# A change to a kernel

A Trainium2 kernel in raw Bass. Each change is traced through the code before it is run; then its result is given, and at the end why.

## The inputs

From the reference program:

~~~python
D_MODEL = 1024
BATCH = 1
SEQ = 1024
DEPTH = 1
DEC_BATCH = 1
DEC_SEQ = 32
PAST_LEN = 1024
CHUNK = 64
EPS = 1e-6
D_CONV = D_MODEL
CONV_W = 3
N_HEADS = 8
HEAD_DIM = 64
V_DIM = 2 * HEAD_DIM
QK_WIDTH = N_HEADS * 2 * HEAD_DIM
ATTN_WIDTH = N_HEADS * V_DIM
ROPE_THETA = 10000.0
Q_BLOCK = 128
IN_SPLITS = [D_CONV, 2 * D_CONV, 3 * D_CONV,
             3 * D_CONV + QK_WIDTH,
             3 * D_CONV + 2 * QK_WIDTH,
             3 * D_CONV + 2 * QK_WIDTH + ATTN_WIDTH]
IN_WIDTH = 3 * D_CONV + 2 * QK_WIDTH + ATTN_WIDTH + 2 * D_MODEL
N_KEYS = 128
N_EXPERTS = N_KEYS * N_KEYS
PEER_HEADS = 8
PEER_TOPK = 16
D_KEY = 256
PEER_BLOCK = 128
kernel_name = 'hybrid_conv_diffattn_peer_stream_step'
_drawn_inputs = setup_inputs
def setup_inputs(seed: int = 0) -> dict:
    key = jax.random.key(seed)
    ks = jax.random.split(key, 24)
    L = DEPTH
    nrm = lambda k, shape, scale: jax.random.normal(k, shape, jnp.float32) * scale
    return {
        'x_prompt': nrm(ks[0], (BATCH, SEQ, D_MODEL), 1.0),
        'x_sample': nrm(ks[1], (DEC_BATCH, DEC_SEQ, D_MODEL), 1.0),
        'cache_k': nrm(ks[2], (L, DEC_BATCH, PAST_LEN, N_HEADS, 2, HEAD_DIM), 1.0),
        'cache_v': nrm(ks[3], (L, DEC_BATCH, PAST_LEN, N_HEADS, V_DIM), 1.0),
        'state_conv': nrm(ks[4], (L, DEC_BATCH, CONV_W - 1, D_CONV), 1.0),
        'norm1_g': 1.0 + nrm(ks[5], (L, D_MODEL), 0.02),
        'w_in': nrm(ks[6], (L, D_MODEL, IN_WIDTH), D_MODEL ** -0.5),
        'b_gate': nrm(ks[7], (L, 2, D_MODEL), 0.02),
        'conv_w': nrm(ks[8], (L, CONV_W, D_CONV), CONV_W ** -0.5),
        'q_norm_g': 1.0 + nrm(ks[9], (L, HEAD_DIM), 0.02),
        'k_norm_g': 1.0 + nrm(ks[10], (L, HEAD_DIM), 0.02),
        'lam_q1': nrm(ks[11], (L, HEAD_DIM), 0.1),
        'lam_k1': nrm(ks[12], (L, HEAD_DIM), 0.1),
        'lam_q2': nrm(ks[13], (L, HEAD_DIM), 0.1),
        'lam_k2': nrm(ks[14], (L, HEAD_DIM), 0.1),
        'subln_g': 1.0 + nrm(ks[15], (L, V_DIM), 0.02),
        'w_conv_out': nrm(ks[16], (L, D_CONV, D_MODEL), D_CONV ** -0.5),
        'w_attn_out': nrm(ks[17], (L, ATTN_WIDTH, D_MODEL), ATTN_WIDTH ** -0.5),
        'w_o': nrm(ks[18], (L, D_MODEL, D_MODEL), D_MODEL ** -0.5),
        'norm2_g': 1.0 + nrm(ks[19], (L, D_MODEL), 0.02),
        'peer_wq': nrm(ks[20], (L, D_MODEL, PEER_HEADS * D_KEY), D_MODEL ** -0.5),
        'peer_q_g': 1.0 + nrm(ks[21], (L, D_KEY), 0.02),
        'peer_subkeys': nrm(ks[22], (L, 2, N_KEYS, D_KEY // 2), (D_KEY // 2) ** -0.5),
        'peer_u': nrm(jax.random.fold_in(ks[23], 0), (L, N_EXPERTS, D_MODEL), D_MODEL ** -0.5),
        'peer_v': nrm(jax.random.fold_in(ks[23], 1), (L, N_EXPERTS, D_MODEL), PEER_HEADS ** -0.5),
    }
def setup_inputs(seed=0):
    import zlib
    import numpy as np
    out = dict(_drawn_inputs(seed))
    spreads = {}
    factors = {'b_gate': 4.938, 'q_norm_g': 3.45, 'subln_g': 9.822, 'norm2_g': 4.022, 'peer_q_g': 11.8}
    for name, (base, spread) in spreads.items():
        noise = np.random.default_rng([zlib.crc32(name.encode()), seed]).standard_normal(out[name].shape)
        drawn = base * np.exp(spread * noise) if base else spread * noise
        out[name] = __import__('jax').numpy.asarray(drawn.astype(out[name].dtype))
    for name, factor in factors.items():
        out[name] = (out[name] * factor).astype(out[name].dtype)
    return out
~~~

## The kernel

This version passes the check below. Parts that the changes do not touch are left out, as marked.

~~~python
from contextlib import ExitStack
import numpy as np
import concourse.bass as bass
from concourse import mybir
F32 = mybir.dt.float32
U32 = mybir.dt.uint32
ALU = mybir.AluOpType
ACT = mybir.ActivationFunctionType
AX = mybir.AxisListType
ds = bass.ds
P = 128
D = 1024
DC = D // P
SEQ, DEC = 1024, 32
ROWS = SEQ + DEC
NT = SEQ // P
PAST = 1024
HEADS = 8
HD = 64
VD = 128
GROUPS = 4
GW = 2 * VD
CHUNK = 64
EPS = 1e-6
# ... lines 25 to 27 left out
PART = ROWS // 3
QCOL, KCOL, VCOL = 3 * D, 4 * D, 5 * D
GACOL, GBCOL = 6 * D, 7 * D
TOPK = 16
NKEYS = 128
PH = 8
PQ = 2048
SLOTS = PH * TOPK
RING = 7
WRING = 5
QUAD = 4
# ... lines 39 to 46 stand in the diff
def hold(eng, sem, value, passed):
    eng.wait_ge(sem, value)
    if not isinstance(value, int):
        eng.sem_inc(passed, 1)
def semaphores(ctx, nc, block, names):
    return {n: ctx.enter_context(nc.semaphore(f"{block}_{n}")) for n in names.split()}
def parts(tensor, first, n, width):
    return tensor[:, first:first + n * width].rearrange("p (n w) -> p n w", n=n)
def group_cols(a, col):
    return a[:, ds(col, GW)].rearrange("(c p) n -> p c n", p=P)
def build_norm1(nc, A, keep):
    with ExitStack() as ctx:
        def sb(name, shape, dt=F32):
            return ctx.enter_context(nc.sbuf_tensor("n1_" + name, shape, dt))
# ... lines 61 to 77 left out
        ps = [ctx.enter_context(nc.psum_tensor(f"n1_ps{b}", [P, 2, 512], F32)) for b in range(2)]
# ... lines 79 to 81 left out
        def _(sp):
# ... lines 83 to 97 left out
            def load(t, b, src):
                hold(sp, s["xn_done"], t + 1, s["passed_sp"])
                sp.dma_start(xt[:rows_of(t), b, :], src).then_inc(x_in[b], 16)
# ... lines 101 to 110 left out
        def _(act):
# ... lines 112 to 116 left out
            def keep_turned(t, b):
                n = rows_of(t)
                hold(act, s["tr_done"], t + 3, s["passed_act"])
                nc.scalar.copy(keep["xnT"][:, 0:4, ds(t * P, n)],
                               ps[b][:, 0, :].rearrange("p (c r) -> p c r", c=4)[:, :, 0:n]).then_inc(s["cpa"], 1)
# ... lines 122 to 131 left out
        def _(pool):
            ident = keep["ident"]
            nc.gpsimd.memset(ident[:], 0.0)
            nc.gpsimd.memset(keep["mhalf"][:], -0.5)
# ... lines 136 to 138 left out
            def rsqrt(t, b):
                hold(pool, s["sq_done"], t + 1, s["passed_pool"])
                nc.gpsimd.tensor_scalar(rr[:, b:b + 1], ss[:, b:b + 1], EPS, None, ALU.add)
                pool.drain()
                nc.gpsimd.tensor_tensor(rr[:, b:b + 1], rr[:, b:b + 1], keep["mhalf"][:, 0:1],
                                        ALU.pow).then_inc(s["r_done"], 1)
# ... lines 145 to 149 left out
        def _(dve):
# ... lines 151 to 158 left out
            def keep_turned(t, b):
                n = rows_of(t)
                hold(dve, s["tr_done"], t + 3, s["passed_dve"])
                nc.vector.tensor_copy(keep["xnT"][:, 4:8, ds(t * P, n)],
                                      ps[b][:, 1, :].rearrange("p (c r) -> p c r", c=4)[:, :, 0:n]).then_inc(s["cpd"], 1)
# ... lines 164 to 171 left out
            for k, (ta, tb) in enumerate(((keep["qa"], keep["qb"]), (keep["ka"], keep["kb"]))):
# ... lines 173 to 180 left out
            nc.vector.tensor_reduce(lamd[:], lamp[:], AX.X, ALU.add).then_inc(s["lam_d"], 1)
# ... lines 182 to 184 left out
            nc.vector.tensor_scalar(keep["neglam"][:], keep["neglam"][:], -LAM0, None, ALU.add)
        @block.tensor
        def _(pe):
            pe.sem_inc(s["tr_done"], 2)
            pe.wait_ge(s["ident_done"], 1)
            def tile(t, b):
# ... lines 191 to 194 left out
                for c in range(DC):
                    o = ps[b][:, c // 4, (c % 4) * P:(c % 4) * P + n]
                    last = nc.tensor.transpose(o, xn[:n, b, c * P:(c + 1) * P], keep["ident"][:n, :n])
                last.then_inc(s["tr_done"], 1)
# ... lines 199 to 202 left out
def build_attention(nc, A, keep):
    NU = 2 * (NT + 1)
    with ExitStack() as ctx:
        def sb(name, shape, dt=F32):
            return ctx.enter_context(nc.sbuf_tensor("at_" + name, shape, dt))
        s = semaphores(ctx, nc, "at", "w_in0 w_in1 w_in2 kc_in vc_in pj_done evq evv sq_done ss_done rr_done "
# ... lines 209 to 250 left out
        S = ctx.enter_context(nc.psum_tensor("at_S", [P, 4, 512], F32))
        B = [ctx.enter_context(nc.psum_tensor(f"at_B{k}", [P, 512], F32)) for k in range(4)]
        T = B[0:2]
        O = [B[2][:, 0:GW], B[2][:, GW:2 * GW]]
        F = B[3]
# ... lines 256 to 271 left out
        def _(sp):
# ... lines 273 to 344 left out
        def _(pe):
            def cached_keys(g):
                pe.wait_ge(s["kc_in"], 16 * (g + 1))
                for m in range(4):
                    pe.wait_ge(s["kct_cp"], 4 * g + m + 1)
                    for k in range(4):
                        last = nc.tensor.transpose(S[:, 2 + m % 2, k * P:(k + 1) * P],
                                                   kc[:, 4 * (m % 2) + k, (m // 2) * P:(m // 2 + 1) * P], ident[:])
                    last.then_inc(s["kct_done"], 1)
            def project(g, u):
# ... lines 355 to 363 left out
                for c in range(DC):
                    last = nc.tensor.matmul(B[u % 4][:n, 0:GW], xnT[:, c, t * P:t * P + n], w[kind][:, c, :],
                                            start=(c == 0), stop=(c == DC - 1))
                last.then_inc(s["pj_done"], 1)
            def turn(g, u):
# ... lines 369 to 372 left out
                for h in range(2):
                    src = qf[:n, u % 4, h * P:(h + 1) * P] if kind == 0 else kf[:n, t, h * P:(h + 1) * P]
                    last = nc.tensor.transpose(S[:, u % 2, h * P:h * P + n], src, ident[:n, :n])
                last.then_inc(s["tr_done"], 1)
            def score(g, i, components=(0, 1)):
                h, t = divmod(i, NT + 1)
                n, nk = rows_of(t), keys(t)
                for c in components:
# ... lines 381 to 391 left out
                    for k, keys_ap in parts:
                        last = nc.tensor.matmul(o[:, k:k + keys_ap.shape[1]], q, keys_ap, start=True, stop=True)
                    last.then_inc(s["sc_done"], 1)
            def turn_weights(g, i):
# ... lines 396 to 402 left out
                for k in range(blocks):
                    m = min(P, nk - k * P)
                    o = T[0][:m, k * DEC:(k + 1) * DEC] if t == NT else T[k // 4][:, (k % 4) * P:(k % 4 + 1) * P]
                    last = nc.tensor.transpose(o, p[:n, i % 2, 0, k * P:k * P + m], ident[:n, :n])
                    if k == min(3, blocks - 1) and t < NT or t == NT and k == blocks - 1:
                        last.then_inc(s["at_a"], 1)
                    elif k == blocks - 1:
                        last.then_inc(s["at_d"], 1)
# ... lines 411 to 414 left out
            def weigh(g, i):
# ... lines 416 to 422 left out
                for k in range(blocks):
# ... lines 424 to 429 left out
                    last = nc.tensor.matmul(O[i % 2][:n, 0:VD], a, v, start=(k == 0), stop=(k == blocks - 1))
                last.then_inc(s["pv_done"], 1)
            def conv_unit(g, i, halfway=None):
# ... lines 433 to 443 left out
                for c in range(DC):
                    if halfway and c == DC // 2:
                        halfway()
                    last = nc.tensor.matmul(F[:, 0:PART], wf[m % 2][:, c, :], xnT[:, c, part * PART:(part + 1) * PART],
                                            start=(c == 0), stop=(c == DC - 1))
                last.then_inc(s["f_done"], 1)
# ... lines 450 to 485 left out
        def _(act):
# ... lines 487 to 507 left out
            def exps(g, i, components=(0, 1)):
                t = i % (NT + 1)
                n, nk = rows_of(t), keys(t)
                for c in components:
                    act.wait_ge(s["mx_done"], 2 * NU * g + 2 * i + c + 1)
                    nc.scalar.activation(p[:n, i % 2, c, 0:nk], scores(c, t, n)[:, 0:nk], ACT.Exp, scale=QKS,
                                         bias=nb[:n, i % 2, c:c + 1],
                                         accum_out=Z[:n, i % 2, c:c + 1]).then_inc(s["ex_done"], 1)
            def keep_weights(g, i):
# ... lines 517 to 519 left out
                if t == NT:
                    last = PAST // P * DEC
                    nc.scalar.copy(aT[:, i % 2, 0:last], T[0][:, 0:last])
                    nc.scalar.copy(aT[:DEC, i % 2, last:cols], T[0][:DEC, last:cols]).then_inc(s["tc_a"], 1)
# ... lines 524 to 544 left out
            with act.Fori(0, GROUPS) as g:
# ... lines 546 to 556 left out
                exps(g, 0)
                for i in range(NU):
                    before_sample = i % (NT + 1) == NT - 1
                    if i + 1 < NU:
                        exps(g, i + 1, (0,) if before_sample else (0, 1))
# ... lines 562 to 565 left out
                    if before_sample:
                        exps(g, i + 1, (1,))
# ... lines 568 to 570 left out
        def _(pool):
            def rsqrt(dst, src, done):
                nc.gpsimd.tensor_scalar(dst, src, EPS, None, ALU.add)
                pool.drain()
                nc.gpsimd.tensor_tensor(dst, dst, keep["mhalf"][:dst.shape[0], 0:dst.shape[1]],
                                        ALU.pow).then_inc(done, 1)
# ... lines 577 to 591 left out
        def _(dve):
            def segs(ap):
                return ap.rearrange("p (a d) -> p a d", d=HD)
            def mean_square(g, u):
                n = rows_of(u % (NT + 1))
                dve.wait_ge(s["sq_done"], NU * g + u + 1)
                nc.vector.tensor_reduce(ss[:n, u % 2, :], segs(sq[:n, u % 2, :]), AX.X, ALU.add).then_inc(s["ss_done"], 1)
            def rotate(g, u):
# ... lines 600 to 602 left out
                ta, tb = ((keep["qa"], keep["qb"]), (keep["ka"], keep["kb"]))[kind]
# ... lines 604 to 622 left out
                nc.vector.tensor_tensor(dst, t1[:n, :], t2[:n, :], ALU.add).then_inc(s["qf_done"], 1)
# ... lines 624 to 636 left out
            def difference(g, i):
# ... lines 638 to 646 left out
                nc.vector.scalar_tensor_tensor(out=p[:n, i % 2, 0, 0:nk], in0=p[:n, i % 2, 0, 0:nk],
                                               scalar=rz[:n, 0:1], in1=p[:n, i % 2, 1, 0:nk],
                                               op0=ALU.mult, op1=ALU.add).then_inc(s["a_done"], 1)
# ... lines 650 to 662 left out
            def conv_step(g, i):
                half, (kind, part) = i // 9, divmod(i % 9, 3)
                cc = g * 2 + half
                if kind == 1:
# ... lines 667 to 670 left out
                    for (zp, up), (_, cp) in zip(part_pieces(F, U[:, 2:], part, 2), part_pieces(F, C, part, 0)):
                        last = nc.vector.tensor_tensor(up, zp, cp, ALU.mult)
                    last.then_inc(s["u_done"], 1)
                elif kind == 2:
                    if part == 0:
# ... lines 676 to 678 left out
                        for j in (1, 2):
                            dve.drain()
                            nc.vector.scalar_tensor_tensor(out=Y[:], in0=U[:, j:j + m], scalar=cw[:, j, ds(cc, 1)],
                                                           in1=Y[:], op0=ALU.mult, op1=ALU.add)
# ... lines 683 to 689 left out
                    for (zp, yp), (_, op) in zip(part_pieces(F, Y, part, 2), part_pieces(F, cvr[:, half, :], part, 0)):
                        last = nc.vector.tensor_tensor(op, zp, yp, ALU.mult)
                    last.then_inc(s["y_done"], 1)
# ... lines 693 to 723 left out
def plan(rb):
    n = BLOCKS[rb][1]
    first, ahead, rate, gap = PLAN[rb]
    at, ends = first * (ahead if first < 0 else rate), []
    def slot_of(at):
        return at / (ahead if at < 0 else rate)
    for j in range(MID):
        if j == 40:
            at += gap * rate
            ends.append(slot_of(at))
            at += gap * rate
        at += 6 * 512 if 32 <= j < 40 else 8 * n + (3 * 256 if j >= 40 else 0)
        ends.append(slot_of(at))
    return ends[:40] + ends[41:], ends[40]
def low_block(keep, slot):
    return keep["low"][:, slot * D:(slot + 1) * D]
def advance(steps, k):
    while steps[0] <= k:
        steps[0] = next(steps[1], SLOTS * (NT + 2))
def started(steps):
    return [next(steps), steps]
def build_tail(nc, A, keep):
    with ExitStack() as ctx:
        def sb(name, shape, dt=F32):
            return ctx.enter_context(nc.sbuf_tensor("tl_" + name, shape, dt))
        s = semaphores(ctx, nc, "tl", "consts gain setup xn_in cv_in o_in x_in x1_out xs_out z_done a_used d_used mix_done "
                       "x_done sq_done se_done r_done xn_done xt_done xtc qt_done sm_done sc_cp sc_out qss_done rq_done "
# ... lines 751 to 753 left out
        landed = [ctx.enter_context(nc.semaphore(f"tl_landed{k}")) for k in range(RING)]
# ... lines 755 to 757 left out
        LAST = NT * SLOTS + DEC
        PASSES = len(BLOCKS)
        ringx = sb("ringx", [P, (RING - 4) * 2 * D])
        ring = [parts(keep["mix"] if k < 4 else ringx, k % 4 * 2 * D, 2, D) for k in range(RING)]
# ... lines 762 to 767 left out
        X = sb("X", [P, 3, D])
# ... lines 769 to 782 left out
        qss = sb("qss", [P, 3 * PH])
        rq = sb("rq", [P, (NT + 1) * PH])
# ... lines 785 to 803 left out
        hg = sb("hg", [P, TOPK])
        hw = sb("hw", [P, TOPK])
        dg = sb("dg", [P, DIAGS, P])
        ps = ctx.enter_context(nc.psum_tensor("tl_ps", [P, 8, 512], F32))
        acc = ps[:, 0:2, :].rearrange("p a b -> p (a b)")
        ident = keep["ident"]
        block = ctx.enter_context(nc.Block())
        def rows_in(ap, t):
            return ap[t * P:t * P + rows_of(t), :]
        def x_rows(t):
# ... lines 814 to 823 stand in the diff
        def _(sp):
            def load_mid(m):
                if m >= WRING:
                    sp.wait_ge(s["z_done"], m - WRING + 1)
                sp.dma_start(low_block(keep, m % WRING), A["wall"][m % MID]).then_inc(l_in[m % WRING], 16)
            def load_merge(rb):
                col, n, _ = BLOCKS[rb]
                if rb:
                    sp.wait_ge(s["z_done"], MID * rb)
                    sp.wait_ge(s["sm_done"], 16 * rb)
                for dst, src, done in ((cvT, "cv_t", "cv_in"), (oT, "o_t", "o_in")):
                    sp.dma_start(dst[:, :, 0:n], A[src].rearrange("(c p) r -> p c r", p=P)[:, :, col:col + n]).then_inc(s[done], 16)
            def load_xn(rb):
                col, n, _ = BLOCKS[rb]
                if rb > 1:
                    sp.wait_ge(s["z_done"], MID * (rb - 1) + 32)
# ... lines 840 to 856 left out
            for rb in range(PASSES):
                tiles = BLOCKS[rb][2]
                for m in range(MID):
                    if m == 45:
                        for i, t in enumerate(tiles):
                            sp.wait_ge(s["x_done"], 3 * rb + i + 1)
                            sp.dma_start(rows_in(A["x1"], t), X[:rows_of(t), i, :]).then_inc(s["x1_out"], 16)
                        for i, t in enumerate(tiles):
                            sp.wait_ge(s["xn_done"], 3 * rb + i + 1)
                            sp.dma_start(rows_in(A["xs"], t), X[:rows_of(t), i, :]).then_inc(s["xs_out"], 16)
                    if rb * MID + m >= WRING:
                        load_mid(rb * MID + m)
                    if rb and m == 2:
                        load_merge(rb)
                    if m == 54 and rb + 1 < PASSES:
# ... lines 872 to 878 left out
        def _(pool):
            nc.gpsimd.memset(ones[:], 1.0)
            nc.gpsimd.memset(ssx[:], 1.0)
            nc.gpsimd.memset(qss[:], 1.0)
# ... lines 883 to 889 left out
                nc.gpsimd.affine_select(out=sel[:], in_=sel[:], compare_op=ALU.not_equal, fill=1.0, base=-DEC * q,
                                        pattern=[[-1, DEC]], channel_multiplier=1)
                pool.drain()
            pool.sem_inc(s["sel_done"], 1)
            def middle(rb):
                ends, turn = plan(rb)
                tiles = BLOCKS[rb][2]
                for i, t in enumerate(tiles):
                    n = rows_of(t)
# ... lines 899 to 916 stand in the diff
                                   A["sc"][t, u % 2 * 2:u % 2 * 2 + 2, :, :].rearrange("q p n -> p q n")).then_inc(sc_in[u % 2], 16)
            def gather(q):
                t, k = divmod(q, SLOTS)
                if k % 64 == 0:
                    pool.wait_ge(s["idx_ready"], 2 * t + k // 64 + 1 if t < NT else NU + 1)
                if q >= RING:
                    if npe(q + 1 - RING) > npe(q - RING):
                        pool.wait_ge(s["used_pe"], npe(q + 1 - RING))
                    else:
                        pool.wait_ge(s["used_dve"], ndve(q + 1 - RING))
# ... lines 927 to 942 stand in the diff
                pe.wait_ge(l_in[b % WRING], 16 * (b // WRING + 1))
            def middle(rb):
                col, n, tiles = BLOCKS[rb]
                base, ab, db = MID * rb, 32 * rb, 16 * rb
                ends, turn = plan(rb)
                src = (xn0 if rb == 0 else xnr, cvT, xn0 if rb == 0 else xnr, oT)
                def small(qb):
# ... lines 950 to 956 stand in the diff
                        at = i * PH + qb // 2
                        nc.tensor.matmul(ps[:, 7, at:at + 1], qsq[:, qb % 3, i * P:(i + 1) * P], ones[:],
                                         start=(qb == 0 and i == 0), stop=(qb % 2 == 1), skip_group_check=True)
                        last = nc.tensor.matmul(ps[:, 4 + i, qb % 4 * P:(qb % 4 + 1) * P], qT[:, qb % 3, i * P:(i + 1) * P],
                                                skT[:, qb % 2, :], start=True, stop=True)
                    last.then_inc(s["sm_done"], 1)
                for j in range(32):
                    cc, k = divmod(j, 4)
                    for c in range(DC):
                        yield ends[j] - (DC - 1 - c) * (ends[1] - ends[0]) / DC
# ... lines 967 to 975 left out
                                pe.wait_ge(s["cv_in" if k == 1 else "o_in"], 16 * (rb + 1))
                            landed_block(base + j)
                        w = low_block(keep, (base + j) % WRING).rearrange("p (c n) -> p c n", c=DC)
                        last = nc.tensor.matmul(ps[:, 2 + k, 0:n], w[:, c, :], src[k][:, c, 0:n], start=(c == 0), stop=(c == DC - 1))
                    last.then_inc(s["z_done"], 1)
                for c in range(DC):
                    for i, t in enumerate(tiles):
                        m = rows_of(t)
                        for h in range(2):
# ... lines 985 to 991 stand in the diff
                                                    low_block(keep, (base + 32 + c) % WRING)[:, h * 512:(h + 1) * 512],
                                                    start=(c == 0), stop=(c == DC - 1))
                    last.then_inc(s["z_done"], 1)
                for i, t in enumerate(tiles):
                    m = rows_of(t)
                    for h in range(2):
                        yield turn + i + h / 2
                        if h == 0:
                            pe.wait_ge(s["xn_done"], 3 * rb + i + 1)
                        for c in range(4 * h, 4 * h + 4):
                            last = nc.tensor.transpose(ps[:, 2 + 2 * i + h, c % 4 * P:c % 4 * P + m], X[:m, i, c * P:(c + 1) * P],
                                                       ident[:m, :m])
                    last.then_inc(s["xt_done"], 1)
                for qb in range(2 * PH):
                    for c in range(DC):
                        yield ends[40 + qb] - (DC - c) * (ends[41] - ends[40]) / (DC + 1)
                        if c == 0:
                            if qb == 0:
                                pe.wait_ge(s["xtc"], 3 * (rb + 1))
                            if qb >= 2:
                                pe.wait_ge(s["a_used"], ab + 16 + qb - 1)
                            landed_block(base + 40 + qb)
                        w = low_block(keep, (base + 40 + qb) % WRING).rearrange("p (c n) -> p c n", c=DC)
                        last = nc.tensor.matmul(ps[:, 2 + qb % 2, 0:n], w[:, c, :], xT[:, c, 0:n], start=(c == 0), stop=(c == DC - 1))
                    last.then_inc(s["z_done"], 1)
                    if qb:
                        yield ends[40 + qb]
                        small(qb - 1)
                yield ends[MID - 1] + 2
                small(2 * PH - 1)
            def weigh(q):
                t, k = divmod(q, SLOTS)
                pe.wait_ge(s["dg_done"], npe(q) + 1)
                if k == 0 and t:
                    pe.wait_ge(s["part_done"], t)
                final = SLOTS - 1 if t < NT else DEC - 1
                for h in range(2):
                    last = nc.tensor.matmul(acc[:, h * 512:(h + 1) * 512], dg[:, npe(q) % DIAGS, :],
# ... lines 1030 to 1038 stand in the diff
                if q >= 0 and not by_dve(q):
                    weigh(q)
            pe.wait_ge(s["sel_done"], 1)
            pe.wait_ge(s["acc_done"], NT + 1)
            for h in range(2):
                last = nc.tensor.matmul(ps[:DEC, 2 + h, :], sel[:], xb[:, 1, h * 512:(h + 1) * 512], start=True, stop=True)
            last.then_inc(s["fin_d"], 1)
        @block.scalar
        def _(act):
            def middle(rb):
                col, n, tiles = BLOCKS[rb]
                base, ab, db = MID * rb, 32 * rb, 16 * rb
                ends, turn = plan(rb)
                def spread(ap):
                    return ap.unsqueeze(1).to_broadcast([P, P // DEC, DEC])
                for cc in range(DC):
                    for k in range(2):
                        yield ends[4 * cc + 2 * k] + 2
# ... lines 1057 to 1061 left out
                        nc.scalar.activation(G[:, k, 0:n], ps[:, 2 + 2 * k, 0:n], ACT.Sigmoid, bias=bg[:, k, cc:cc + 1]).then_inc(s["a_used"], 1)
                for i, t in enumerate(tiles):
                    m = rows_of(t)
                    yield ends[39] + 3 + i
                    if rb and i == 0:
                        act.wait_ge(s["sc_out"], 192 * rb)
# ... lines 1068 to 1071 left out
                for i, t in enumerate(tiles):
                    m = rows_of(t)
                    yield turn + i + 2
                    act.wait_ge(s["xt_done"], 3 * rb + i + 1)
                    for h in range(2):
                        nc.scalar.copy(xT[:, 4 * h:4 * h + 4, i * P:i * P + m],
                                       ps[:, 2 + 2 * i + h, :].rearrange("p (c r) -> p c r", c=4)[:, :, 0:m])
                    act.drain().then_inc(s["xtc"], 1)
                def keep_scores(quad):
                    act.wait_ge(s["sm_done"], 16 * rb + 4 * quad + 4)
                    at = 4 * rb + quad
                    if at:
                        act.wait_ge(s["sc_out"], 48 * at)
                    for i in range(3):
                        nc.scalar.copy(stage[:, i, :], ps[:, 4 + i, :]).then_inc(s["sc_cp"], 1)
                    act.wait_ge(s["sc_cp"], 3 * (at + 1))
                    for i, t in enumerate(tiles):
                        act.dma_start(A["sc"][t, quad], stage[:, i, :]).then_inc(s["sc_out"], 16)
                for qb in range(2 * PH):
                    yield ends[40 + qb] + 2
                    act.wait_ge(s["z_done"], base + 40 + qb + 1)
                    if qb >= 3:
                        act.wait_ge(s["sm_done"], 16 * rb + qb - 2)
                    z = ps[:, 2 + qb % 2, :]
                    full = min(n, 2 * P) if n < 3 * P else n
                    nc.scalar.activation(qsq[:, qb % 3, 0:full], z[:, 0:full], ACT.Square, scale=256 ** -0.5)
                    nc.scalar.copy(qT[:, qb % 3, 0:full], z[:, 0:full])
                    if full < n:
                        nc.scalar.activation(qsq[:, qb % 3, full:].rearrange("p (a b) -> p a b", b=DEC), spread(z[:, full:n]),
                                             ACT.Square, scale=256 ** -0.5)
                        nc.scalar.copy(qT[:, qb % 3, full:].rearrange("p (a b) -> p a b", b=DEC), spread(z[:, full:n]))
                    act.drain().then_inc(s["qt_done"], 1)
                    act.sem_inc(s["a_used"], 1)
                    if qb % 4 == 1 and qb > 4:
                        yield ends[40 + qb] + 3
                        keep_scores(qb // 4 - 1)
                yield ends[MID - 1] + 5
                keep_scores(3)
            def exps():
                for u in range(NU):
                    yield unit_at(u, 12) + 1
                    act.wait_ge(s["gm_done"], u + 1)
                    nc.scalar.activation(best[:], best[:], ACT.Exp).then_inc(s["ge_done"], 1)
# ... lines 1115 to 1129 left out
                    nc.scalar.activation(dg[:, npe(q) % DIAGS, :], ident[:], ACT.Copy, scale=hw[:, j:j + 1]).then_inc(s["dg_done"], 1)
            def load_x1(t):
                act.wait_ge(s["x1_out"], 48 * (t // 3 + 1))
                act.dma_start(xa[:rows_of(t)], rows_in(A["x1"], t)).then_inc(s["xa_in"], 16)
            def load_row(t):
                act.wait_ge(s["xs_out"], 48 * (t // 3 + 1))
                if t < NT:
                    act.dma_start(xb[:, t % 2, :], rows_in(A["xs"], t)).then_inc(s["xb_in"], 16)
                else:
# ... lines 1139 to 1153 stand in the diff
                    load_row(t + 1)
                if k == 8 and t:
                    act.wait_ge(s["acc_done"], t)
                    act.dma_start(A["y_prompt"][0, (t - 1) * P:t * P, :], xa[:]).then_inc(s["y_out"], 16)
                if k == 20 and t:
                    act.wait_ge(s["y_out"], 16 * t)
                    load_x1(t)
                slot(q)
        @block.vector
        def _(dve):
            def head_first(u, h):
                half = u % 2
                if h == 0:
                    dve.wait_ge(sc_in[half], 16 * (u // 2 + 1))
                src = [sch[:, half, 2 * h + c, :] for c in range(2)]
                for c in range(2):
                    nc.vector.max(m16[:, c, 0:8], src[c])
                dve.drain()
                for c in range(2):
                    nc.vector.max_index(itop[:, h, c, 0:8], m16[:, c, 0:8], src[c])
                    nc.vector.match_replace(sw2[:, c, :], m16[:, c, 0:8], src[c], LOW)
                dve.drain()
            def head_second(h):
# ... lines 1177 to 1181 left out
                nc.vector.tensor_tensor(cand[:].rearrange("p (i j) -> p i j", i=TOPK),
                                        m16[:, 0, :].unsqueeze(2).to_broadcast([P, TOPK, TOPK]),
                                        m16[:, 1:2, :].to_broadcast([P, TOPK, TOPK]), ALU.add)
                dve.drain()
            def head_third(h):
                nc.vector.max(best[:, h, 0:8], cand[:])
                dve.drain()
                nc.vector.max_index(pick[:, h, 0:8], best[:, h, 0:8], cand[:])
                nc.vector.match_replace(cand2[:], best[:, h, 0:8], cand[:], LOW)
                dve.drain()
                nc.vector.max(best[:, h, 8:16], cand2[:])
                dve.drain()
                nc.vector.max_index(pick[:, h, 8:16], best[:, h, 8:16], cand2[:])
# ... lines 1195 to 1201 stand in the diff
                nc.vector.tensor_tensor(best[:], best[:], gs[:].unsqueeze(2).to_broadcast([P, 4, TOPK]), ALU.subtract)
                dve.drain()
                nc.vector.tensor_tensor(best[:], best[:], scale.unsqueeze(2).to_broadcast([P, 4, TOPK]),
                                        ALU.mult).then_inc(s["gm_done"], 1)
            def places():
                flat = pick[:].rearrange("p h k -> p (h k)")
                nc.vector.tensor_scalar(pk[:, 0, :], flat, 4, None, ALU.logical_shift_right)
                nc.vector.tensor_scalar(pk[:, 1, :], flat, TOPK - 1, None, ALU.bitwise_and)
                nc.vector.tensor_copy(itf[:], itop[:])
# ... lines 1211 to 1214 left out
            def keys_of(c):
# ... lines 1216 to 1221 left out
                nc.vector.tensor_reduce(e01[:, c], oh[:], AX.X, ALU.add)
                dve.drain()
            def weights_end(u):
                place, slots = u // 2 % 2, slice(u % 2 * 64, u % 2 * 64 + 64)
                nc.vector.scalar_tensor_tensor(out=idx[:, place, slots], in0=e01[:, 0].rearrange("p h k -> p (h k)"),
                                               scalar=float(NKEYS), in1=e01[:, 1].rearrange("p h k -> p (h k)"),
                                               op0=ALU.mult, op1=ALU.add)
                nc.vector.drain().then_inc(s["idx_ready"], 1)
                dve.wait_ge(s["ge_done"], u + 1)
                nc.vector.tensor_reduce(gs[:], best[:], AX.X, ALU.add)
# ... lines 1232 to 1237 left out
            def routing():
                for u in range(NU):
                    for j in range(12):
                        yield unit_at(u, j)
                        if j % 3 == 0:
                            head_first(u, j // 3)
                        elif j % 3 == 1:
                            head_second(j // 3)
                        else:
                            head_third(j // 3)
                    yield unit_at(u, 12)
                    weights_start(u)
                    places()
                    for c in range(2):
                        yield unit_at(u, 13 + c)
                        keys_of(c)
                    yield unit_at(u, 15)
                    weights_end(u)
            def middle(rb):
                col, n, tiles = BLOCKS[rb]
                base, ab, db = MID * rb, 32 * rb, 16 * rb
                ends, turn = plan(rb)
                for cc in range(DC):
                    for k in range(2):
                        yield ends[4 * cc + 2 * k + 1] + 2
                        dve.wait_ge(s["a_used"], ab + 2 * cc + k + 1)
                        dve.wait_ge(s["z_done"], base + 4 * cc + 2 * k + 2)
                        nc.vector.tensor_tensor(M[:, k, 0:n], ps[:, 3 + 2 * k, 0:n], G[:, k, 0:n], ALU.mult).then_inc(s["d_used"], 1)
                    dve.drain()
                    nc.vector.tensor_tensor(mixT[:, cc, 0:n], M[:, 0, 0:n], M[:, 1, 0:n], ALU.add).then_inc(s["mix_done"], 1)
                    dve.drain()
                for i, t in enumerate(tiles):
                    m = rows_of(t)
                    yield ends[39] + 2 + i
                    dve.wait_ge(s["x_in"], 48 * (rb + 1))
                    dve.wait_ge(s["z_done"], base + 40)
                    nc.vector.tensor_tensor(X[:m, i, :], ps[:m, 2 + 2 * i:4 + 2 * i, :].rearrange("p a b -> p (a b)"), X[:m, i, :],
                                            ALU.add).then_inc(s["x_done"], 1)
                for i, t in enumerate(tiles):
                    m = rows_of(t)
                    yield turn - 2 + i / 2
                    dve.wait_ge(s["sq_done"], 3 * rb + i + 1)
                    nc.vector.tensor_scalar(rx[:m, i:i + 1], ssx[:m, i:i + 1], EPS, None, ALU.add).then_inc(s["se_done"], 1)
                for i, t in enumerate(tiles):
                    m = rows_of(t)
                    yield turn - 1 + i
                    if rb == 0 and i == 0:
                        dve.wait_ge(s["gain"], 16)
                    dve.wait_ge(s["r_done"], 3 * rb + i + 1)
# ... lines 1287 to 1295 stand in the diff
                    dve.wait_ge(s["xb_in"], 16 * (t + 1) if t < NT else 16 * (NT + 4))
                dve.wait_ge(landed[q % RING], 16 * (q // RING + 1))
                nc.vector.tensor_tensor_reduce(out=ring[q % RING][:, 0, :], in0=ring[q % RING][:, 0, :], in1=xb[:, t % 2, :],
                                               scale=1.0, scalar=0.0, op0=ALU.mult, op1=ALU.add,
                                               accum_out=hd[:, k % TOPK:k % TOPK + 1]).then_inc(s["dots_done"], 1)
            def add_row(q):
                t, k = divmod(q, SLOTS)
                dve.wait_ge(s["hw_done"], ndve(q) + 1)
                dve.wait_ge(s["xa_in"], 16 * (t + 1))
                if ndve(q):
                    dve.wait_ge(s["used_dve"], ndve(q))
                nc.vector.scalar_tensor_tensor(out=xa[:], in0=ring[q % RING][:, 1, :], scalar=hw[:, k % TOPK:k % TOPK + 1],
                                               in1=xa[:], op0=ALU.mult, op1=ALU.add).then_inc(s["used_dve"], 1)
            def add_part(t):
                dve.wait_ge(s["used_pe"], npe((t + 1) * SLOTS))
                dve.wait_ge(s["xa_in"], 16 * (t + 1))
                if ndve((t + 1) * SLOTS):
                    dve.wait_ge(s["used_dve"], ndve((t + 1) * SLOTS))
                nc.vector.tensor_tensor(xa[:], acc[:, :], xa[:], ALU.add).then_inc(s["part_done"], 1)
                nc.vector.drain().then_inc(s["acc_done"], 1)
            dve.wait_ge(s["consts"], 48)
            for c in range(2):
# ... lines 1318 to 1326 stand in the diff
            for q in range(LAST):
                t, k = divmod(q, SLOTS)
                if q == NT * SLOTS:
                    for p in range(4):
                        quad = slice(p * DEC, (p + 1) * DEC)
                        nc.vector.tensor_copy(idx[quad, 1, 0:DEC], idx[quad, 0, quad])
                        nc.vector.tensor_copy(gw[quad, 1, 0:DEC], gw[quad, 0, quad])
                    nc.vector.drain().then_inc(s["idx_ready"], 1)
                    dve.sem_inc(s["gw_done"], 1)
                dot(q)
                if k == 1 and t:
                    add_part(t - 1)
                for step in steps:
                    advance(step, q)
                if q >= 2 and by_dve(q - 2):
                    add_row(q - 2)
            dve.wait_ge(s["used_pe"], npe(LAST))
# ... lines 1344 to 1347 left out
            nc.vector.tensor_tensor(xb[:DEC, 1, :], ps[:DEC, 2:4, :].rearrange("p a b -> p (a b)"), xa[:DEC, :], ALU.add)
            nc.vector.drain().then_inc(s["acc_done"], 1)
def build(nc, A):
    with ExitStack() as ctx:
        def sb(name, shape, dt=F32):
            return ctx.enter_context(nc.sbuf_tensor(name, shape, dt))
        keep = {"ident": sb("ident", [P, P]), "mhalf": sb("mhalf", [P, 8]), "mix": sb("mix", [P, DC * D]),
                "low": sb("low", [P, DC * D])}
        with ExitStack() as trunk:
            def tsb(name, shape):
                return trunk.enter_context(nc.sbuf_tensor(name, shape, F32))
            keep["xnT"] = tsb("xnT", [P, DC, ROWS])
            for name in ("qa", "qb", "ka", "kb"):
# ... lines 1361 to 1378 left out
def rope_tables():
    half = HD // 2
    inv = np.float32(10000.0) ** (-np.arange(half, dtype=np.float32) / np.float32(half))
# ... lines 1382 to 1389 left out
def laid_out(inputs):
# ... lines 1391 to 1395 left out
    wq = lhs_blocks(np.asarray(inputs["peer_wq"])[0]).reshape(2 * PH, P, D)
# ... lines 1397 to 1401 left out
def program(nc, in_arrays):
# ... lines 1403 to 1405 left out
    for name, (shape, _) in OUTPUTS.items():
# ... lines 1407 to 1414 left out
def kernel(**inputs):
# ... lines 1416 to 1426 left out
    return tuple(np.asarray(got[f"out_{name}"]).reshape(shape) for name, (_, shape) in OUTPUTS.items())
~~~

## The check

Each version is built for the chip and then run in the instruction-level simulator with its race detector on. The run must end, and the outputs must be finite and agree with the reference within bounds. A version can fail by a data race, a semaphore race, a deadlock, NaN or inf, wrong values, a read of memory that it has not written, or a refusal by the build. The simulator fills memory that was never written with NaN and refuses most reads of bytes that still belong to an earlier tile. The race detector takes semaphore waits and drains, with what follows from them, as order. Queue order serves between TensorE's matmuls and transposes, except in the row-tile case below; on another engine it does not order a compute instruction's write after an earlier compute instruction's read, whatever the distance. It also counts as data races, when nothing orders them, two engines on one PSUM bank and 32-partition quadrant, reads included; two matmuls from different row tiles of one tiling mode into one bank and quadrant; and two Pool instructions in which different Q7 cores both read or both write the same 16 partitions, the cores being counted from each operand's start partition. A wait on an engine's compute instruction covers its earlier compute instructions. Most reads of SBUF or PSUM bytes last written under another tensor's name are refused, padding included.

## Change 1, to the kernel above

~~~diff
--- before.py
+++ after.py
@@ -39,8 +39,8 @@
 DIAGS = 4
 BLOCKS = ((0, 3 * P, (0, 1, 2)), (3 * P, 3 * P, (3, 4, 5)), (6 * P, 2 * P + DEC, (6, 7, 8)))
 MID = 56
-START = -20
-PLAN = ((0, 1, 1, 0), (-18, 1600, 700, 7), (262, 1, 420, 7))
+START = -140
+PLAN = ((-137.2, 1600, 1600, 7), (-5.5, 1600, 780, 7), (262, 1, 420, 7))
 DVE_TO, DVE_EVERY = 256, 4
 def rows_of(t):
     return DEC if isinstance(t, int) and t == NT else P
@@ -814,10 +814,12 @@
             return A["x_sample"][0] if t == NT else A["x_prompt"][0, t * P:(t + 1) * P, :]
         def unit_at(u, j):
             if u == 0:
-                return j - 18
+                return j - 20
             if u < 4:
-                return (1, 42, 84)[u - 1] + 5 * j // 2
+                return (3, 44, 84)[u - 1] + 5 * j // 2
             return (u // 2 - 1) * SLOTS + 3 + u % 2 * 60 + 7 * j // 2
+        def heads(ap, half):
+            return ap.rearrange("p (i h) -> p i h", h=PH)[:, :, 4 * half:4 * half + 4]
         def table(t):
             return t % 2 if t < NT else 1
         @block.sync
@@ -899,18 +901,19 @@
                     yield turn - 1 + i / 2 + RING - 3
                     pool.wait_ge(s["se_done"], 3 * rb + i + 1)
                     nc.gpsimd.tensor_tensor(rx[:n, i:i + 1], rx[:n, i:i + 1], keep["mhalf"][:n, 0:1], ALU.pow).then_inc(s["r_done"], 1)
-                yield ends[MID - 1] + 4 + RING - 3
-                pool.wait_ge(s["qss_done"], rb + 1)
-                for i in range(3):
-                    at = (tiles[0] + i) * PH
-                    last = nc.gpsimd.tensor_tensor(rq[:, at:at + PH], qss[:, i * PH:(i + 1) * PH], keep["mhalf"][:, 0:PH], ALU.pow)
-                last.then_inc(s["rq_done"], 1)
+                for half in range(2):
+                    yield (ends[48] + 3 if half == 0 else ends[55] + 4) + RING - 3
+                    pool.wait_ge(s["qss_done"], 2 * rb + half + 1)
+                    for i in range(3):
+                        at, src = (tiles[0] + i) * PH + 4 * half, i * PH + 4 * half
+                        last = nc.gpsimd.tensor_tensor(rq[:, at:at + 4], qss[:, src:src + 4], keep["mhalf"][:, 0:4], ALU.pow)
+                    last.then_inc(s["rq_done"], 1)
             def scores():
                 for u in range(NU):
                     t = u // 2
                     ready = plan(t // 3)[0][MID - 1] + 8 if t >= 3 else -1
-                    yield max(unit_at(u - 2, 16), unit_at(u - 1, 3), ready) + RING if u > 2 else -1
-                    pool.wait_ge(s["sc_out"], 16 * 12 * (t // 3 + 1))
+                    yield max(unit_at(u - 2, 16), unit_at(u - 1, 3), ready) + RING if u > 2 else (-22, -1, -1)[u]
+                    pool.wait_ge(s["sc_out"], 16 * (6 if u == 0 else 12 * (t // 3 + 1)))
                     if u >= 2:
                         pool.wait_ge(s["idx_ready"], u - 1)
                     pool.dma_start(sch[:, u % 2, :, :].rearrange("p (q k) d -> p q (k d)", q=2),
@@ -927,16 +930,14 @@
                 nc.gpsimd.indirect_dma_start(
                     out=ring[q % RING].rearrange("p a d -> p (a d)"), out_offset=None, in_=A["peer_uv"],
                     in_offset=bass.IndirectOffsetOnAxis(ap=idx[:, table(t), k:k + 1], axis=0)).then_inc(landed[q % RING], 16)
-            for _ in middle(0):
-                pass
             loads = started(scores())
-            advance(loads, -1)
-            steps = [started(middle(rb)) for rb in range(1, PASSES)]
-            for q in range(LAST):
+            steps = [started(middle(rb)) for rb in range(PASSES)]
+            for q in range(START, LAST):
                 for step in steps:
                     advance(step, q)
                 advance(loads, q)
-                gather(q)
+                if q >= 0:
+                    gather(q)
         @block.tensor
         def _(pe):
             def landed_block(b):
@@ -950,7 +951,9 @@
                     pe.wait_ge(s["qt_done"], 16 * rb + qb + 1)
                     if qb == 0:
                         pe.wait_ge(s["setup"], 2)
-                        pe.wait_ge(s["rq_done"], rb)
+                        pe.wait_ge(s["rq_done"], 2 * rb)
+                    if qb == 8:
+                        pe.wait_ge(s["qss_done"], 2 * rb + 1)
                     if qb % 4 == 0:
                         pe.wait_ge(s["sc_cp"], 12 * rb + 3 * (qb // 4))
                     for i in range(3):
@@ -985,7 +988,7 @@
                             yield ends[32 + c] - (5 - 2 * i - h) * (ends[33] - ends[32]) / 6
                             if c == 0 and i == 0 and h == 0:
                                 pe.wait_ge(s["mix_done"], DC * (rb + 1))
-                                pe.wait_ge(s["rq_done"], rb)
+                                pe.wait_ge(s["rq_done"], 2 * rb)
                             if i == 0 and h == 0:
                                 landed_block(base + 32 + c)
                             last = nc.tensor.matmul(ps[:m, 2 + 2 * i + h, :], mixT[:, c, i * P:i * P + m],
@@ -1030,9 +1033,7 @@
                                             ring[q % RING][:, 1, h * 512:(h + 1) * 512], start=k == 0,
                                             stop=k == final, skip_group_check=True)
                 last.then_inc(s["used_pe"], 1)
-            for _ in middle(0):
-                pass
-            steps = [started(middle(rb)) for rb in range(1, PASSES)]
+            steps = [started(middle(rb)) for rb in range(PASSES)]
             for q in range(START, LAST):
                 for step in steps:
                     advance(step, q)
@@ -1139,15 +1140,14 @@
                     for q in range(4):
                         act.dma_start(xb[q * DEC:(q + 1) * DEC, t % 2, :], rows_in(A["xs"], t)).then_inc(s["xb_in"], 16)
             act.wait_ge(s["consts"], 48)
-            for _ in middle(0):
-                pass
-            load_row(0)
-            load_x1(0)
-            steps = [started(exps())] + [started(middle(rb)) for rb in range(1, PASSES)]
+            steps = [started(exps())] + [started(middle(rb)) for rb in range(PASSES)]
             for q in range(START, LAST):
                 t, k = divmod(q, SLOTS)
                 for step in steps:
                     advance(step, q)
+                if q == -6:
+                    load_row(0)
+                    load_x1(0)
                 if q < 0:
                     continue
                 if k == 4 and t < NT:
@@ -1195,7 +1195,7 @@
                 dve.drain()
             def weights_start(u):
                 t = u // 2
-                dve.wait_ge(s["rq_done"], t // 3 + 1)
+                dve.wait_ge(s["rq_done"], 2 * (t // 3) + u % 2 + 1)
                 scale = rq[:, t * PH + u % 2 * 4:t * PH + u % 2 * 4 + 4]
                 nc.vector.tensor_copy(gs[:], best[:, :, 0])
                 dve.drain()
@@ -1287,9 +1287,11 @@
                     dve.wait_ge(s["x1_out"], 48 * rb + 48)
                     nc.vector.scalar_tensor_tensor(out=X[:m, i, :], in0=X[:m, i, :], scalar=rx[:m, i:i + 1], in1=g2b[:m],
                                                    op0=ALU.mult, op1=ALU.mult).then_inc(s["xn_done"], 1)
-                yield ends[MID - 1] + 4
-                dve.wait_ge(s["sm_done"], 16 * (rb + 1))
-                nc.vector.tensor_scalar(qss[:], ps[:, 7, 0:3 * PH], EPS, None, ALU.add).then_inc(s["qss_done"], 1)
+                for half in range(2):
+                    yield ends[48] + 3 if half == 0 else ends[55] + 4
+                    dve.wait_ge(s["sm_done"], 16 * rb + 8 * (half + 1))
+                    nc.vector.tensor_scalar(heads(qss[:], half), heads(ps[:, 7, 0:3 * PH], half), EPS, None,
+                                            ALU.add).then_inc(s["qss_done"], 1)
             def dot(q):
                 t, k = divmod(q, SLOTS)
                 if k == 0:
@@ -1318,9 +1320,7 @@
                 nc.vector.tensor_scalar(skT[:, c, :], skT[:, c, :], gq[:, c:c + 1], None, ALU.mult)
             dve.wait_ge(s["setup"], 1)
             nc.vector.drain().then_inc(s["setup"], 1)
-            for _ in middle(0):
-                pass
-            steps = [started(middle(rb)) for rb in range(1, PASSES)] + [started(routing())]
+            steps = [started(middle(rb)) for rb in range(PASSES)] + [started(routing())]
             for q in range(START, 0):
                 for step in steps:
                     advance(step, q)
~~~

### Trace

1. Diff in order.
- START -20→-140. PLAN[0] becomes (-137.2,1600,1600,7); PLAN[1] becomes (-5.5,1600,780,7).
- `unit_at` moves for u=0, 1, 2. New view `heads` picks columns of `qss` and of PSUM bank 7.
- Pool middle: `rq` is made in two halves, so `rq_done` counts 2 per pass. The score load of u=0 waits `sc_out` 96 and sits at slot -22. Pool's loop starts at START and gathers only at q>=0.
- PE small: `rq_done` 2*rb at qb 0, and a new `qss_done` wait at qb 8. PE block 32: `rq_done` 2*rb. PE's serial pass 0 is removed.
- ACT: serial pass 0 removed; `load_row(0)`, `load_x1(0)` move to q=-6.
- DVE: `weights_start` waits 2*(t//3)+u%2+1; `qss` is written in two halves; serial pass 0 removed.

2. Plan for pass 0. n=384, at=-219520. ends[j]=-137.2+1.92(j+1), so ends[0]=-135.28 and ends[39]=-60.4. turn=-53.4. ends[40+m]=-46.4+2.4(m+1): ends[48]=-24.8, ends[49]=-22.4, ends[53]=-12.8, ends[55]=-8. PE's first yield is -135.28-1.68=-136.96, above -140, so nothing is bunched before the start.

3. Do passes 0 and 1 mix on one engine? Pass 1 starts with at=-8800: ends[0]=-3.58, ends[1]=-1.66.
- PE: the last pass 0 yield is -6, the first of pass 1 is -5.26.
- ACT: -3 against -1.58. DVE: -4 against 0.34.
- If -6 rounds just upward, PE takes it at q=-5, and `for step in steps` still advances middle(0) first. The pass order on each queue is kept.

4. Bank 7. PE writes column i*8+qb//2. small(0) to small(7) fill heads 0 to 3 of each tile, which is what `heads(…,0)` takes: columns 0-3, 8-11, 16-19. DVE waits `sm_done` 16*rb+8. Could small(8) write bank 7 during that read? `if qb == 8: pe.wait_ge(s["qss_done"], 2 * rb + 1)` stops it, and the z matmuls between use banks 2 and 3. The `start` flag is set only at qb 0, i 0, so no later clear hits an open pair. Second half: `sm_done` 16*(rb+1). The next bank 7 write, in block 32 of the next pass, waits `rq_done` 2*rb, which follows both reads through Pool.

5. Does the new PE wait close a cycle? In pass 0 small(8) stands at -22.4 (q=-22). DVE's half 0 is at -21.8 (q=-21), needing `sm_done` 8, and small(7) is before small(8) in PE order. DVE's routing begins at q=-20, after it. Pass 1: ends[48]=159560/780=204.6, DVE at 208, small(8) at 210. Pass 2: ends[48]=241872/420=575.9, DVE 579, small(8) 584. Each time small(7) is issued first, and DVE's half 0 needs nothing from small(8).

6. The chain for unit 0. Pool at q=-22 waits `sc_out` 96. ACT's keep_scores(0) and (1) give 48 each. keep_scores(1) is at ends[49]+3=-19.4 (q=-19), after ACT's qb 9, which needs z_done 50 and `sm_done` 7. PE issues z(9) before small(8), so both come. Pool stands still until then; does ACT up to -19 need Pool work later than -22? Its pass 0 waits there are `sm_done`, `z_done`, `sc_out`, `sc_cp`; the rsqrt work of Pool is near slot -50. No cycle.
DVE at q=-20 waits `sc_in[0]` 16, supplied then. Pool's half 0 power is at -21.8+4=-17.8 (q=-17) and `qss_done` 1 exists. DVE's `weights_start(0)` at -8 takes `rq_done` 1. ACT's exps(0) at -7 takes `gm_done` 1. DVE's `weights_end(0)` at -5 takes `ge_done` 1.

7. Is 96 a unique count? Quad 2 is issued only after `act.wait_ge(s["sc_out"], 48 * at)` with at=2, hence 96. So 96 means that quads 0 and 1 have fully landed, and unit 0 reads `A["sc"][0, 0:2]`. The partial-increment danger that the Trainium skill describes in its DMA page cannot enter.

8. Pool at q=-1: load u=1 waits 192. keep_scores(3) is on ACT at q=-2, needing small(15), PE at q=-5. PE's small(12) needs `sc_cp` 9, from keep_scores(2) at -9.8, after z(13), which PE issues before small(12). ACT is held at -7 by exps, whose source is DVE at -8, already traced. Load u=2, also -1, waits `idx_ready` 1, DVE at -5, so `sch` half 0 is no longer read. Pool's half 1 is near slot 0 with `qss_done` 2 from DVE near -4. gather(0) waits `idx_ready` 1.
u=3: max(43, 51)+7=58; `idx_ready` 2 comes at DVE slot 3+37=40. gather(64) needs the same.

9. `rq` and `qss` hazards. `at` runs to (8*8)+4+4=72, the width of `rq`. `mhalf[:, 0:4]` fits its 8 columns. DVE may read rq columns 0-3 of a tile while Pool writes 4-7: disjoint. The next pass's `qss` writes follow sm_done 16*rb+8, behind small(0)'s `rq_done` 2*rb, so Pool's reads are finished. The increment on the third power covers the first two. Pool's memset of `qss` is covered for DVE by its `r_done` wait. u=6 waits 3, u=17 waits 6; the total is 6.

10. Early loads at q=-6. `load_row(0)` waits `xs_out` 48 and `load_x1(0)` waits `x1_out` 48; sync issues those at m=45, long after turn. Can pass 1 increments meet these waits? Its x_done is on DVE behind dot(0), which needs `xb_in`, and the ACT work past these waits. Ordered. Aliases of `xa`, `xb` would be declared in left-out lines; no guess is made.

11. Ring against pass 0 tails. gather(0) now follows only `idx_ready` 1, not the end of pass 0. `ring` lies in `keep["mix"]` and `ringx`. The only printed operand special to pass 0 is `xn0`, used in blocks 0 to 31, all before small(7) and so before `idx_ready` 1. The other working buffers also live beside gathers in passes 1 and 2.

12. Pass 1 banks. PE's j=2 (bank 4) comes after ACT reads for keep_scores(3); the guarding lines for cc=0 are left out and unchanged. The order of both passes on ACT and PE is as before, so the edge they must supply is the same one. Block 32 of pass 1 is near slot 118; `rq_done` 2 is at Pool slot 0.
Pass 1 ends at 186440/780=239. ACT keep_scores(3) is at 244, the u=6 load at 247+7=254, head_first(6) at 259; `rq_done` 4 at 247. Pass 2 begins near 266.

13. Operands: the 3-D DVE `tensor_scalar` reads one PSUM input in fp32 and writes SBUF; Pool touches SBUF only. Both are legal. No buffer grows.

14. Weighing: no fault found in printed lines. The riskiest new access is DVE's read of bank 7 halfway through the small matmuls, closed by the `qss_done` wait at qb 8. The remaining doubt lies in left-out waits and aliases that may have leaned on a serial pass 0. The forecast is a pass.

Verdict before the run: it passes the check (chance of passing: 85 in 100).

### Result

The version passed the check. It also gave the right result on a Trainium2 chip.

## Why change 1 passed

A near version failed with a data race:

~~~text
PsumBankConflict: PSUM bank conflict (core 0): PE WRITE(tl_ps) and the earlier DVE READ(tl_ps) both use PSUM bank 7, partitions 0-31, and nothing orders them: the earlier instruction is DVE instruction #1416 and engine PE is only synchronized with DVE instructions through #1415.
[cut]
~~~

From that version to this one:

~~~diff
--- before.py
+++ after.py
@@ -41,5 +41,5 @@
 MID = 56
 START = -140
-PLAN = ((-133.2, 1600, 1600, 7), (-5, 1600, 700, 7), (262, 1, 420, 7))
+PLAN = ((-137.2, 1600, 1600, 7), (-5.5, 1600, 780, 7), (262, 1, 420, 7))
 DVE_TO, DVE_EVERY = 256, 4
 def rows_of(t):
@@ -815,5 +815,5 @@
         def unit_at(u, j):
             if u == 0:
-                return j - 16
+                return j - 20
             if u < 4:
                 return (3, 44, 84)[u - 1] + 5 * j // 2
@@ -903,5 +903,5 @@
                     nc.gpsimd.tensor_tensor(rx[:n, i:i + 1], rx[:n, i:i + 1], keep["mhalf"][:n, 0:1], ALU.pow).then_inc(s["r_done"], 1)
                 for half in range(2):
-                    yield ends[47 + 8 * half] + 4 + RING - 3
+                    yield (ends[48] + 3 if half == 0 else ends[55] + 4) + RING - 3
                     pool.wait_ge(s["qss_done"], 2 * rb + half + 1)
                     for i in range(3):
@@ -913,5 +913,5 @@
                     t = u // 2
                     ready = plan(t // 3)[0][MID - 1] + 8 if t >= 3 else -1
-                    yield max(unit_at(u - 2, 16), unit_at(u - 1, 3), ready) + RING if u > 2 else (-18, -1, -1)[u]
+                    yield max(unit_at(u - 2, 16), unit_at(u - 1, 3), ready) + RING if u > 2 else (-22, -1, -1)[u]
                     pool.wait_ge(s["sc_out"], 16 * (6 if u == 0 else 12 * (t // 3 + 1)))
                     if u >= 2:
@@ -953,4 +953,6 @@
                         pe.wait_ge(s["setup"], 2)
                         pe.wait_ge(s["rq_done"], 2 * rb)
+                    if qb == 8:
+                        pe.wait_ge(s["qss_done"], 2 * rb + 1)
                     if qb % 4 == 0:
                         pe.wait_ge(s["sc_cp"], 12 * rb + 3 * (qb // 4))
@@ -1287,5 +1289,5 @@
                                                    op0=ALU.mult, op1=ALU.mult).then_inc(s["xn_done"], 1)
                 for half in range(2):
-                    yield ends[47 + 8 * half] + 4
+                    yield ends[48] + 3 if half == 0 else ends[55] + 4
                     dve.wait_ge(s["sm_done"], 16 * rb + 8 * (half + 1))
                     nc.vector.tensor_scalar(heads(qss[:], half), heads(ps[:, 7, 0:3 * PH], half), EPS, None,
~~~

Bank 7 could most easily have broken. DVE now reads it halfway through a pass, through `heads(ps[:, 7, 0:3 * PH], half)`, while PE still has heads 4 to 7 to write into the same bank. `sm_done` at `16 * rb + 8` orders small(0) to small(7) before the read. In pass 0 only `pe.wait_ge(s["qss_done"], 2 * rb + 1)` at qb 8 orders the read before small(8).

In pass 0 small(8)'s other waits, on `qt_done` and on `sc_cp` 12 * rb + 6, come from ACT and do not cover that DVE read. Different columns do not help: the message and the skill's PSUM page both count bank and quadrant.

The near version lacks this wait. Its message names a PE write to bank 7 after DVE read #1416, with PE synchronized only through #1415. The pair is likely the half-0 read and small(8); the message does not give the pass. Moving the read from `ends[47 + 8 * half] + 4` to `ends[48] + 3` changes only its issue place and orders nothing across engines.

Before the change, one read followed all sixteen smalls, and PE's `rq_done` waits held the next pass. The new wait closes no cycle: small(7) is issued first, and the read needs nothing from small(8).

The trace in hindsight. The forecast was right. Step 4 decided it, with the `qss_done` wait at qb 8; step 5 showed that this wait cannot deadlock, and its slots recount: -22.4 against -21.8, 204.6, 584. Step 12 is false in "Pass 2 begins near 266": PE's first yield is 267.49 - 4.80, about 262.7. Nothing rested on that number. Step 10 is false in "long after turn": DVE's gain multiply at turn - 1 + i itself waits for `x1_out` 48 * rb + 48, so the x1 stores go out before it, and the xs stores follow `xn_done`; both still precede slot -6. Step 11 is false in "follows only `idx_ready` 1, not the end of pass 0": Pool's load of u=1 at slot -1 waits for `sc_out` 192, and it stands before gather(0) and needs `sm_done` 16. The real order is stronger than the one the step assumed, so the verdict is unharmed. Steps 10, 11 and 12 leaned on left-out aliases and guards; the run settles those doubts for the checker, and the chip run gave the right result. Step 5 did not mention small(8)'s `sc_cp` 6 wait, but step 6's chain supplies it: of PE's small matmuls keep_scores(1) needs only `sm_done` 8.

To carry over. When one PSUM readout is split so that a reader takes part of a bank while TensorE still has other columns of it to write, check for a wait in each direction: writes before the read, and the read before the next write. Slot numbers and disjoint columns supply neither.
